# A change to a kernel

A Trainium2 kernel in raw Bass. Each change is traced through the code before it is run; then its result is given, and at the end why.

## The inputs

From the reference program:

~~~python
D_MODEL = 1024
BATCH = 1
SEQ = 256
DEPTH = 2
CHUNK = 64
Q_BLOCK = 128
EPS = 1e-6
N_EVEN = (DEPTH + 1) // 2
N_ODD = DEPTH // 2
A_HEADS = 8
A_NOPE = 64
A_ROPE = 32
A_V = 64
A_Q_LORA = 256
A_KV_LORA = 128
A_THETA = 10000.0
B_HEADS = 8
B_DH = 64
B_LEFT_CHUNKS = 8
B_BAND = B_LEFT_CHUNKS + 1
B_REL_CLIP = 128
EVEN_IN = A_Q_LORA + A_KV_LORA + A_ROPE + 3 * B_HEADS * B_DH
EVEN_MIX = A_HEADS * A_V + B_HEADS * B_DH
C_HEADS = 8
C_DH = 64
C_ROPE = C_DH // 4
ROPE_THETA = 500000.0
C_MIX = C_HEADS * 2 * C_DH
FF_DENSE = 2752
N_EXPERTS = 8
TOP_K = 2
FF_EXPERT = 3584
kernel_name = 'hybrid_mla_band_diffattn_moe_trunk'
_drawn_inputs = setup_inputs
def setup_inputs(seed: int = 0) -> dict:
    key = jax.random.key(seed)
    ks = iter(jax.random.split(key, 40))
    nrm = lambda shape, scale: jax.random.normal(next(ks), shape, jnp.float32) * scale
    gain = lambda shape: 1.0 + nrm(shape, 0.1)
    d = D_MODEL
    x = nrm((BATCH, SEQ, d), 1.0)
    positions = (jax.random.randint(next(ks), (BATCH, 1), 0, 8192, dtype=jnp.int32)
                 + jnp.arange(SEQ, dtype=jnp.int32)[None, :])
    return {
        'x': x,
        'positions': positions,
        'ev_norm_mix': gain((N_EVEN, d)),
        'ev_w_in': nrm((N_EVEN, d, EVEN_IN), d ** -0.5),
        'ev_g_cq': gain((N_EVEN, A_Q_LORA)),
        'ev_g_ckv': gain((N_EVEN, A_KV_LORA)),
        'ev_w_uq': nrm((N_EVEN, A_Q_LORA, A_HEADS, A_NOPE + A_ROPE), A_Q_LORA ** -0.5),
        'ev_w_ukv': nrm((N_EVEN, A_KV_LORA, A_HEADS, A_NOPE + A_V), A_KV_LORA ** -0.5),
        'ev_a_qnorm': gain((N_EVEN, A_NOPE + A_ROPE)),
        'ev_a_knorm': gain((N_EVEN, A_NOPE + A_ROPE)),
        'ev_b_qnorm': gain((N_EVEN, B_DH)),
        'ev_b_knorm': gain((N_EVEN, B_DH)),
        'ev_b_rel_bias': nrm((N_EVEN, B_HEADS, 2 * B_REL_CLIP + 1), 0.5),
        'ev_w_out': nrm((N_EVEN, EVEN_MIX, d), EVEN_MIX ** -0.5),
        'ev_norm_ff': gain((N_EVEN, d)),
        'ev_ff_gate': nrm((N_EVEN, d, FF_DENSE), d ** -0.5),
        'ev_ff_up': nrm((N_EVEN, d, FF_DENSE), d ** -0.5),
        'ev_ff_down': nrm((N_EVEN, FF_DENSE, d), FF_DENSE ** -0.5),
        'od_norm_mix': gain((N_ODD, d)),
        'od_w_qkv': nrm((N_ODD, d, 3 * C_MIX), d ** -0.5),
        'od_c_qnorm': gain((N_ODD, C_DH)),
        'od_c_knorm': gain((N_ODD, C_DH)),
        'od_lam_q1': nrm((N_ODD, C_DH), 0.1),
        'od_lam_k1': nrm((N_ODD, C_DH), 0.1),
        'od_lam_q2': nrm((N_ODD, C_DH), 0.1),
        'od_lam_k2': nrm((N_ODD, C_DH), 0.1),
        'od_c_subnorm': gain((N_ODD, 2 * C_DH)),
        'od_w_out': nrm((N_ODD, C_MIX, d), C_MIX ** -0.5),
        'od_norm_ff': gain((N_ODD, d)),
        'od_router': nrm((N_ODD, d, N_EXPERTS), d ** -0.5),
        'od_ex_gate': nrm((N_ODD, N_EXPERTS, d, FF_EXPERT), d ** -0.5),
        'od_ex_up': nrm((N_ODD, N_EXPERTS, d, FF_EXPERT), d ** -0.5),
        'od_ex_down': nrm((N_ODD, N_EXPERTS, FF_EXPERT, d), FF_EXPERT ** -0.5),
    }
def setup_inputs(seed=0):
    import zlib
    import numpy as np
    out = dict(_drawn_inputs(seed))
    spreads = {}
    factors = {'od_lam_k1': 8.0, 'od_lam_k2': 6.587}
    for name, (base, spread) in spreads.items():
        noise = np.random.default_rng([zlib.crc32(name.encode()), seed]).standard_normal(out[name].shape)
        drawn = base * np.exp(spread * noise) if base else spread * noise
        out[name] = __import__('jax').numpy.asarray(drawn.astype(out[name].dtype))
    for name, factor in factors.items():
        out[name] = (out[name] * factor).astype(out[name].dtype)
    return out
~~~

## The kernel

This version passes the check below. Parts that the changes do not touch are left out, as marked.

~~~python
import math
from contextlib import ExitStack
import numpy as np
import concourse.bass as bass
from concourse import mybir
F32 = mybir.dt.float32
F32R = mybir.dt.float32r
I32 = mybir.dt.int32
ALU = mybir.AluOpType
ACT = mybir.ActivationFunctionType
AX = mybir.AxisListType
P = 128
D = 1024
T = 256
TT = T // P
DC = D // P
CHUNK = 64
EPS = 1e-6
NEG = -1e30
A_HEADS, A_NOPE, A_ROPE, A_V, A_QL, A_KVL = 8, 64, 32, 64, 256, 128
A_QK = A_NOPE + A_ROPE
B_HEADS, B_DH, B_CLIP = 8, 64, 128
EVEN_IN = A_QL + A_KVL + A_ROPE + 3 * B_HEADS * B_DH
O_CKV = A_QL
O_KR = O_CKV + A_KVL
O_BQ = O_KR + A_ROPE
O_BK = O_BQ + B_HEADS * B_DH
O_BV = O_BK + B_HEADS * B_DH
C_HEADS, C_DH, C_ROPE = 8, 64, 16
C_MIX = C_HEADS * 2 * C_DH
# ... lines 31 to 34 left out
N = 512
RAW = 7
SPLIT = 3
UNIT = 2048
FCH = -(-FF // N)
FK = -(-FF // P)
ECH = FE // N
# ... lines 42 to 48 left out
G_AQ, G_AK, G_BQ, G_BK, G_CQ, G_CK, G_SUB = 35, 36, 37, 38, 39, 40, 41
G_ROWS = 42
# ... lines 51 to 83 left out
STREAM = weight_stream()
DENSE = len(STREAM)
EXPERT = expert_stream()
AT = {item: n for n, item in enumerate(STREAM)}
NARROW = 4
# ... lines 89 to 95 left out
    found = [m for m in range(max(0, n - RAW - NARROW), n) if raw_of(m) == raw_of(n)]
# ... lines 97 to 113 left out
def trunk(nc, w, out):
    with ExitStack() as ctx:
        ctx.enter_context(nc.allow_non_contiguous_dma(reason="short gain, position and router loads"))
        def sb(name, shape, dt=F32):
            return ctx.enter_context(nc.sbuf_tensor(name, shape, dt))
        def sem(name):
            return ctx.enter_context(nc.semaphore(name))
# ... lines 121 to 124 left out
        xT_hi = sb("xT_hi", [P, DC, T], F32R)
        xT_lo = sb("xT_lo", [P, DC, T], F32R)
        hT_hi = sb("hT_hi", [P, 4, T], F32R)
        hT_lo = sb("hT_lo", [P, 4, T], F32R)
        xs = sb("xs", [P, TT, D])
        ident = sb("ident", [P, P])
# ... lines 131 to 133 left out
        mask = sb("mask", [P, 384])
# ... lines 135 to 138 left out
        gcol = sb("gcol", [P, G_ROWS])
# ... lines 140 to 154 left out
        rs = sb("rs", [P, 80])
        negmax = sb("negmax", [P, 2 * C_HEADS, TT])
        psum_l = sb("psum_l", [P, 2 * C_HEADS, TT])
        rinv = sb("rinv", [P, 2 * C_HEADS, TT])
# ... lines 159 to 165 left out
        WORK = 13760
        with ExitStack() as dense_stage:
            work = dense_stage.enter_context(nc.sbuf_tensor("work", [P, WORK], F32))
# ... lines 169 to 179 left out
        def carve(base, at, *dims):
            n = math.prod(dims)
            assert at + n <= base.shape[1]
            v = base[:, at:at + n]
            names = "abc"[:len(dims)]
            if len(dims) == 1:
                return v
            return v.rearrange(f"p ({' '.join(names)}) -> p {' '.join(names)}",
                               **{k: d for k, d in zip(names[1:], dims[1:])})
        tail = raw[:, NARROW:RAW, :].rearrange("p a b -> p (a b)")
        u0 = carve(work, 0, TT, EVEN_IN)
        qa = carve(work, 3904, TT, A_HEADS * A_QK)
        kva = carve(work, 5440, TT, A_HEADS * (A_NOPE + A_V))
        ka = carve(work, 7488, TT, A_HEADS * A_QK)
        bias = carve(work, 9024, B_HEADS, T)
        S0 = 7
# ... lines 196 to 202 stand in the diff
        sq_b = carve(work, 11072, TT, 2 * B_HEADS * B_DH)
        sqa = carve(work, 11072, TT * A_HEADS, A_QK)
        sqk = carve(work, 11072 + 1536, TT, A_HEADS, A_NOPE)
# ... lines 206 to 213 left out
        u1 = carve(work, 0, TT, 3 * C_MIX)
# ... lines 215 to 219 left out
        pt1 = carve(work, C_MIX, 2, 384)
# ... lines 221 to 223 left out
        ps = ctx.enter_context(nc.psum_tensor("ps", [P, 8, N], F32))
# ... lines 225 to 240 left out
        unit_used = sem("unit_used")
# ... lines 242 to 248 left out
        rel_extended = sem("rel_extended")
        rel_stored = sem("rel_stored")
        bias_landed = sem("bias_landed")
# ... lines 252 to 271 left out
        proj_act = [sem("proj_act0"), sem("proj_act1")]
        proj_vec = [sem("proj_vec0"), sem("proj_vec1")]
        u_squared = sem("u_squared")
        u_sums = sem("u_sums")
        u_roots = sem("u_roots")
# ... lines 277 to 280 left out
        up_vec = sem("up_vec")
# ... lines 282 to 284 left out
        qk_normed = sem("qk_normed")
        qk_psum = sem("qk_psum")
        q_turned = sem("q_turned")
        k_turned = sem("k_turned")
        scores_psum = sem("scores_psum")
        max_ready = sem("max_ready")
        exp_done = sem("exp_done")
# ... lines 292 to 298 stand in the diff
        yT_psum = sem("yT_psum")
        yT_hi = sem("yT_hi")
        yT_ready = sem("yT_ready")
# ... lines 302 to 336 left out
        y_lo_ready = sem("y_lo_ready")
        y_psum = sem("y_psum")
# ... lines 339 to 345 stand in the diff
        def side(j):
            return slice(j % 2 * P, (j % 2 + 1) * P)
# ... lines 348 to 357 stand in the diff
        assert FF - (FCH - 1) * N <= 2 * P
        n_gains = 16
        n_rows = 9
        IN_J = -(-EVEN_IN // N)
# ... lines 362 to 364 left out
        def blocks(bank, n=4):
            return ps[:, bank, 0:n * P].rearrange("p (a b) -> p a b", b=P)
# ... lines 367 to 476 left out
        def _(act):
            chain = [0]
            def link(ins):
                chain[0] += 1
                ins.then_inc(act_chain, 1)
                act.wait_ge(act_chain, chain[0])
# ... lines 483 to 525 left out
            def norm_roots(k):
                act.wait_ge(act_chain, chain[0])
                act.activation(root[:, 2 * k:2 * k + TT], ssq[:, 2 * k:2 * k + TT], ACT.Sqrt,
                               scale=1.0 / D, bias=eps[:, 0:1]).then_inc(root_ready, 1)
            def project(kind, layer, u, total, chunks):
                for j in chunks:
                    a, m = cols(j, total)
                    n = AT[kind, j, 1]
                    split_to(n + SPLIT + 1 if kind != "in" else min(n + SPLIT + 1, AT["out0", 0, 0]))
                    if j == 0:
                        act.wait_ge(rstd_ready, 2 * layer + 1)
# ... lines 537 to 561 stand in the diff
            load_root_table()
            norm_part(0, 0)
# ... lines 564 to 588 left out
            for t in range(TT):
                for m, (a, n) in enumerate(((0, 512), (512, 256))):
                    act.activation(qa[:, t, a:a + n], ps[:, 2 * t + m, 0:n], ACT.Copy).then_inc(up_act, 1)
# ... lines 592 to 595 left out
            act.activation(sqk, kva.rearrange("p t (g d) -> p t g d", d=A_NOPE + A_V)[:, :, :, 0:A_NOPE],
                           ACT.Square).then_inc(a_squared, 1)
            split_to(AT["in", UP_AFTER, 0] + SPLIT + 1)
# ... lines 599 to 604 stand in the diff
            act.activation(sq_b, u0[:, :, O_BQ:O_BV], ACT.Square).then_inc(u_squared, 1)
            act.wait_ge(u_sums, 2)
            act.activation(rs[:, 48:80], ss[:, 48:80], ACT.Sqrt, scale=1.0 / B_DH, bias=eps[:, 0:1]).then_inc(u_roots, 1)
            project("in", 0, u0, EVEN_IN, range(UP_AFTER + 1, IN_J))
# ... lines 609 to 616 stand in the diff
            for i in range(A_HEADS + B_HEADS + TURN_LAG):
                if i in (4, 7, 10):
# ... lines 619 to 628 stand in the diff
            norm_square(1, 0)
            norm_part(6, 1)
# ... lines 631 to 635 left out
            for j in range(FCH + 1):
                for t in range(TT):
                    if j < FCH:
                        split_to(AT["gate", j, t] + SPLIT + 1)
                    if j >= 1:
                        m = cols(j - 1, FF)[1]
                        whole, s = m // P, TT * (j - 1) + t
                        bank = LAST_BANK if j == FCH and t == 1 else 3
# ... lines 644 to 668 left out
            for m in range(2):
                project("qkv", 1, u1, 3 * C_MIX, range(2 * m, 2 * m + 2))
                act.wait_ge(proj_vec[1], 2 * m + 2)
                act.wait_ge(proj_act[1], 2 * m + 2)
# ... lines 673 to 675 left out
                act.activation(part_groups(rs, m), part_groups(ss, m), ACT.Sqrt, scale=1.0 / C_DH, bias=eps[:, 0:1]).then_inc(u_roots, 1)
            project("qkv", 1, u1, 3 * C_MIX, range(4, QKV_J))
            for t in range(TT):
# ... lines 679 to 685 stand in the diff
                act.activation(half_heads(rs, half), half_heads(ss, half), ACT.Sqrt, scale=1.0 / (2 * C_DH), bias=eps[:, 0:1]).then_inc(o_roots, 1)
            for i in range(C_HEADS + TURN_LAG):
                if i < C_HEADS:
                    for m in range(2):
                        exponentials(2 * i + m, A_HEADS + B_HEADS + 2 * i + m, s1, (2 * i + m) % S1)
                if i == C_HEADS:
                    load_root_table()
# ... lines 693 to 704 stand in the diff
                act.wait_ge(landed[r], i * (16 * len(EXPERT) // RAW) + 16 * (DENSE_LANDINGS[r] + q // RAW + 1))
                act.wait_ge(unit_used, i * len(EXPERT) + DENSE + q - SPLIT + 1)
                act.activation(w_hi[:, (DENSE + q) % SPLIT, :], raw[:, r, :], ACT.Copy).then_inc(hi_ready, 1)
            def gathered_hi(p, half):
                act.wait_ge(gather_psum, 4 * p + 2 * half + 1)
                bank = GATHER_BANK[2 * half]
                act.activation(xT_hi[:, 4 * half:4 * half + 4, :], ps[:, bank:bank + 2, :].rearrange("p b (c n) -> p (b c) n", n=T),
                               ACT.Copy).then_inc(x_hi_ready, 1)
            def gathered_lo(p, half):
                act.wait_ge(gather_psum, 4 * p + 2 * half + 2)
                bank = GATHER_BANK[2 * half + 1]
# ... lines 716 to 812 left out
        def _(dve):
            chain = [0]
            def link(ins):
                chain[0] += 1
                ins.then_inc(vec_chain, 1)
                dve.wait_ge(vec_chain, chain[0])
# ... lines 819 to 885 left out
            def copy_out(kind, layer, u, total, j):
# ... lines 887 to 889 left out
                dve.wait_ge(unit_used, AT[kind, j, 1] + 1)
                dve.tensor_scalar(u[:, 1, a:a + m], ps[:, 5 + 2 * (j % 2), 0:m], rstd[:, 4 * layer + 1:4 * layer + 2], None,
                                  ALU.mult).then_inc(proj_vec[layer], 1)
            def rotate(x1, x2, cos, sin, tmp):
                dve.tensor_tensor(tmp[0], x1, cos, ALU.mult)
                dve.tensor_tensor(tmp[1], x2, sin, ALU.mult)
                dve.tensor_tensor(tmp[2], x2, cos, ALU.mult)
# ... lines 897 to 929 stand in the diff
            norm_scale(0, G_MIX0, 0, 0)
# ... lines 931 to 959 left out
            for part in (TURN_2, TURN_3):
                link(dve.scalar_tensor_tensor(out=trig[:, :, :, :], in0=turns[:, :, :, :], scalar=-part,
# ... lines 962 to 971 stand in the diff
                ins = dve.tensor_tensor(lamv[:, 2 * m, :], lamv[:, 2 * m, :], lamv[:, 2 * m + 1, :], ALU.mult)
# ... lines 973 to 986 left out
            for t in range(TT):
                dve.tensor_scalar(u0[:, t, 0:O_CKV], u0[:, t, 0:O_CKV], rs[:, t:t + 1], None, ALU.mult)
                dve.tensor_scalar(u0[:, t, O_CKV:O_KR], u0[:, t, O_CKV:O_KR], rs[:, 2 + t:3 + t], None, ALU.mult).then_inc(c_normed, 1)
# ... lines 990 to 992 left out
            for t in range(TT):
                dve.wait_ge(c_psum, t + 1)
                scale(4 + t, t, 3, G_C)
# ... lines 996 to 1006 stand in the diff
            split_to(AT["ukv", 0, 0] + SPLIT + 1)
            dve.wait_ge(a_squared, 1)
            dve.tensor_reduce(ss[:, 0:16], sqa[:, :, 0:A_NOPE], AX.X, ALU.add)
            dve.tensor_reduce(ss[:, 16:32].rearrange("p (t g) -> p t g", t=TT), sqk, AX.X, ALU.add)
            dve.tensor_reduce(ss[:, 32:48], sqa[:, :, A_NOPE:A_QK], AX.X, ALU.add).then_inc(a_sums, 1)
# ... lines 1012 to 1036 left out
            dve.tensor_copy(kh[:, :, :, A_NOPE:A_QK], kr.unsqueeze(2).to_broadcast([P, TT, A_HEADS, A_ROPE])).then_inc(qk_normed, 1)
            dve.wait_ge(u_squared, 2)
# ... lines 1039 to 1063 stand in the diff
            out0 = AT["out0", 0, 0]
            for u in range(A_HEADS + B_HEADS):
                if u in (6, 9, 12):
                    split_to(out0 + u // 3 - 1)
# ... lines 1068 to 1084 stand in the diff
            for j in range(FCH + 1):
                for t in range(TT):
                    if j < FCH:
                        split_to(AT["gate", j, t] + SPLIT + 1)
                    if j >= 1:
                        m = cols(j - 1, FF)[1]
                        whole, s = m // P, TT * (j - 1) + t
                        bank = LAST_BANK if j == FCH and t == 1 else 3
# ... lines 1093 to 1148 left out
            for i in range(C_HEADS + DIFF_LAG):
# ... lines 1150 to 1153 left out
                if i == C_HEADS // 2:
                    split_to(AT["out1", 0, 0] + 2)
# ... lines 1156 to 1162 stand in the diff
                dve.wait_ge(o_squared, half + 1)
                dve.tensor_reduce(half_heads(ss, half), squares, AX.X, ALU.add).then_inc(o_sums, 1)
                dve.wait_ge(o_roots, half + 1)
                link(dve.reciprocal(half_heads(rs, half), half_heads(rs, half)))
                r = half_heads(rs, half)
# ... lines 1168 to 1178 stand in the diff
                k = (DENSE + q) % SPLIT
                dve.tensor_tensor(w_lo[:, k, :], raw[:, raw_of(DENSE + q), :], w_hi[:, k, :].bitcast(F32),
                                  ALU.subtract).then_inc(lo_ready, 1)
# ... lines 1182 to 1365 left out
        def _(pe):
            def split(n):
                pe.wait_ge(lo_ready, n + 1)
                k = {"uq": 2, "ukv": 1, "out0": 2, "out1": 2, "down": 2}.get(STREAM[n][0], 4)
                m = pieces(n)[0][2] if len(pieces(n)) == 1 else 2 * D
                return [x[:, n % SPLIT, 0:m].rearrange("p (k n) -> p k n", k=k) for x in (w_hi, w_lo)]
            def product(out, x_hi, x_lo, hi, lo, start, stop):
                pe.matmul(out, x_hi, hi, start=start, stop=False)
                pe.matmul(out, x_hi, lo, start=False, stop=False)
                return pe.matmul(out, x_lo, hi, start=False, stop=stop)
# ... lines 1376 to 1385 left out
            def last_unit(stage, k, rows, x_hi, x_lo, hi, lo, stop):
                for f in range(4):
                    t, half = quarter(f)
                    tok, col = slice(t * P, (t + 1) * P), slice(half * N, (half + 1) * N)
                    for c, r in enumerate(rows):
                        ins = product(ps[:, 4 + TT * t + half, :], x_hi[0:r, c, tok], x_lo[0:r, c, tok], hi[0:r, c, col], lo[0:r, c, col],
                                      False, c == len(rows) - 1)
                    ins.then_inc(out_psum if f < 3 else unit_used, 1)
                    if f == 2:
                        norm_turn(k, 0)
                for f in range(1, 4):
                    norm_turn(k, f)
# ... lines 1398 to 1409 left out
            def project(layer, kind, total, k, chunks):
                for j in chunks:
                    m = cols(j, total)[1]
                    for u in range(2):
# ... lines 1414 to 1417 left out
                        for t in range(TT):
# ... lines 1419 to 1424 left out
                            tok = slice(t * P, (t + 1) * P)
# ... lines 1426 to 1438 left out
            def turn_heads(f, src, rows):
                if f % 12 >= 4:
                    pe.wait_ge(k_turned if f % 2 else q_turned, f // 2 - 1)
                for n in range(4):
# ... lines 1443 to 1500 stand in the diff
                        for n in range(4):
                            t, nn = divmod(n, 2)
                            tok, col = slice(t * P, (t + 1) * P), slice(nn * N, (nn + 1) * N)
                            ins = product(ps[:, 4 + n, :], xT_hi[:, k, tok], xT_lo[:, k, tok], hi[:, c, col], lo[:, c, col],
                                          k == 0, False)
                    ins.then_inc(unit_used, 1)
# ... lines 1507 to 1525 left out
            hi, lo = split(AT["ukv", 0, 0])
# ... lines 1527 to 1532 left out
            ins.then_inc(unit_used, 1)
            project(0, "in", EVEN_IN, 0, range(UP_AFTER, IN_J))
            pe.wait_ge(qk_normed, 1)
            for t in range(TT):
                for half in range(2):
# ... lines 1538 to 1569 stand in the diff
                for n in range(-(-m // P)):
# ... lines 1571 to 1573 left out
            for j in range(FCH + 1):
                for part, kind in enumerate(("gate", "up")):
                    for u in range(2):
                        if j < FCH:
                            m = cols(j, FF)[1]
                            hi, lo = split(AT[kind, j, u])
# ... lines 1580 to 1624 left out
            pe.wait_ge(q_turned, 10)
            pe.wait_ge(k_turned, 10)
            for i in range(C_HEADS + VALUE_LAG):
                if i < C_HEADS:
                    for m in range(2):
                        r = slice(m * C_DH, (m + 1) * C_DH)
                        scores(16 + 2 * i + m, lambda t: qtc[r, i, t * P:(t + 1) * P], lambda n: ktc[r, i, 0:n])
# ... lines 1632 to 1642 stand in the diff
                pe.wait_ge(hT_copied, f + 1)
                for c in range(4 * half, 4 * half + 4):
# ... lines 1645 to 1652 left out
            def gather(r, bank, width):
                part, half = (xg_hi, xg_lo)[r % 2], r // 2
                each = N // width
                for c in range(4):
                    at = slice(c % each * width, (c % each + 1) * width)
# ... lines 1658 to 1770 left out
        def _(pool):
            pool.wait_ge(rel_extended, 1)
            pool.dma_start(rel_scratch, rel[:, :]).then_inc(rel_stored, 16)
            pool.wait_ge(rel_stored, 16)
# ... lines 1775 to 1780 stand in the diff
        'ev_a_qnorm', 'ev_a_knorm', 'ev_b_qnorm', 'ev_b_knorm', 'ev_b_rel_bias', 'ev_w_out',
# ... lines 1782 to 1800 left out
~~~

## The check

Each version is built for the chip and then run in the instruction-level simulator with its race detector on. The run must end, and the outputs must be finite and agree with the reference within bounds. A version can fail by a data race, a semaphore race, a deadlock, NaN or inf, wrong values, a read of memory that it has not written, or a refusal by the build. The simulator fills memory that was never written with NaN and refuses most reads of bytes that still belong to an earlier tile.

## Change 1, to the kernel above

~~~diff
--- before.py
+++ after.py
@@ -196,7 +196,7 @@
         s0 = carve(work, 11072, S0, 384)
         qta, kta = carve(tail, 0, A_HEADS, T), carve(tail, 2048, A_HEADS, T)
         qtb, ktb = carve(tail, 4096, B_HEADS // 2, T), carve(tail, 5120, B_HEADS // 2, T)
-        pt0 = carve(work, 7488, 2, 384)
+        pt0 = carve(work, 7488, 4, 384)
         bias_rev = carve(tail, 0, B_HEADS, T)
         rel = carve(work, 5440, 384)[0:B_HEADS, :]
         sq_c = carve(work, 11072, TT, O_BQ)
@@ -292,7 +292,9 @@
         diff_done = sem("diff_done")
         p_psum = sem("p_psum")
         p_turned = sem("p_turned")
-        p_turned_mla = sem("p_turned_mla")
+        p_normed = sem("p_normed")
+        bias_scaled = sem("bias_scaled")
+        bias_masked = sem("bias_masked")
         pv_done = sem("pv_done")
         outputs_ready = sem("outputs_ready")
         y_ready = sem("y_ready")
@@ -339,7 +341,9 @@
         scatter_psum = sem("scatter_psum")
         scatter_read = sem("scatter_read")
         stored = sem("stored")
-        SCORE_BANKS = (0, 1, 6)
+        SCORE_BANKS = ((0, 1, 6) * 4 + (1, 6, 1, 6), (0, 1, 6) * 5 + (0,))
+        TURNED_BANK = (4, 5, 4, 0)
+        PAIRS_0 = (A_HEADS + B_HEADS) // 2
         DIFF_LAG, TURN_LAG, VALUE_LAG = 2, 3, 5
         def part_groups(x, m):
             return x[:, 0:TT * 2 * C_GROUPS].rearrange("p (t g) -> p t g", t=TT)[:, :, m * C_GROUPS:(m + 1) * C_GROUPS]
@@ -348,10 +352,14 @@
         def half_heads(x, half):
             return x[:, 0:TT * C_HEADS].rearrange("p (t g) -> p t g", t=TT)[:, :, half * C_HEADS // 2:(half + 1) * C_HEADS // 2]
         def score_bank(unit):
-            return SCORE_BANKS[unit % len(SCORE_BANKS)]
-        def output_bank(layer, n):
-            per, width = (2, 2 * C_DH) if layer else (4, A_V)
-            return 4 + n // per % 2, [t * per * width + n % per * width for t in range(TT)]
+            return SCORE_BANKS[unit // 16][unit % 16]
+        def score_before(unit):
+            found = [v for v in range(unit // 16 * 16, unit) if score_bank(v) == score_bank(unit)]
+            return found[-1] if found else None
+        def output_bank(n):
+            return 4 + n // 2 % 2, [t * 4 * C_DH + n % 2 * 2 * C_DH for t in range(TT)]
+        def turned_outputs(u):
+            return ps[:, TURNED_BANK[u], :].rearrange("p (a b) -> p a b", b=T)
         GATHER_BANK = (2, 0, 2, 0)
         FIRST_BANK = (2, 0, 4, 2)
         LAST_BANK = (4 * (FCH - 1) + 1) % 3
@@ -537,25 +545,33 @@
                     act.wait_ge(unit_used, n + 1)
                     act.activation(u[:, 0, a:a + m], ps[:, 4 + 2 * (j % 2), 0:m], ACT.Copy,
                                    scale=rstd[:, 4 * layer:4 * layer + 1]).then_inc(proj_act[layer], 1)
-            def turn_q(f, dst, rows, col):
+            def scale_bias():
+                act.wait_ge(bias_landed, 16 * B_HEADS)
+                last = bias_rev[:, 0, T - 1:T]
+                keys_first = bass.AP(last.tensor, last.offset, [[last.ap[0][0], P], [T, B_HEADS], [-1, T]])
+                act.activation(bias[:, :, :], keys_first, ACT.Copy, scale=B_DH ** 0.5).then_inc(bias_scaled, 1)
+            def turn_q(f, dst, rows, col, bank=None):
                 act.wait_ge(qk_psum, f + 1)
-                act.activation(dst, blocks(f % 4)[0:rows], ACT.Copy, scale=gcol[0:rows, col:col + 1]).then_inc(q_turned, 1)
+                act.activation(dst, blocks(f % 4 if bank is None else bank)[0:rows], ACT.Copy, scale=gcol[0:rows, col:col + 1]).then_inc(q_turned, 1)
             def exponentials(u, unit, s, slot):
                 act.wait_ge(max_ready, unit + 1)
                 act.activation(s[:, slot, 0:P], s[:, slot, 0:P], ACT.Exp, scale=-1.0,
                                bias=negmax[:, u, 0:1], accum_out=psum_l[:, u, 0:1])
                 act.activation(s[:, slot, P:384], s[:, slot, P:384], ACT.Exp, scale=-1.0,
                                bias=negmax[:, u, 1:2], accum_out=psum_l[:, u, 1:2]).then_inc(exp_done, 1)
-            def turn_p(head, pt):
+            def turn_p(head, pt, slots):
                 act.wait_ge(p_psum, head + 1)
-                if head >= 2:
-                    act.wait_ge(pv_done, head - 1)
-                act.activation(pt[:, head % 2, :], ps[:, 2 + head % 2, 0:384], ACT.Copy).then_inc(p_turned, 1)
-            def turn_y(layer, half):
+                if head >= slots:
+                    act.wait_ge(pv_done, head - slots + 1)
+                act.activation(pt[:, head % slots, :], ps[:, 2 + head % 2, 0:384], ACT.Copy).then_inc(p_turned, 1)
+            def heads_hi(u):
+                act.wait_ge(pv_done, 4 * u + 4)
+                act.activation(xT_hi[:, 2 * u:2 * u + 2, :], turned_outputs(u), ACT.Copy).then_inc(yT_hi, 1)
+            def turn_y(half):
                 for t in range(TT):
                     f = 2 * half + t
-                    act.wait_ge(yT_psum, 4 * layer + f + 1)
-                    scale = 1.0 if layer == 0 else gcol[:, G_SUB:G_SUB + 1]
+                    act.wait_ge(yT_psum, f + 1)
+                    scale = gcol[:, G_SUB:G_SUB + 1]
                     act.activation(xT_hi[:, 4 * half:4 * half + 4, t * P:(t + 1) * P], blocks(f), ACT.Copy,
                                    scale=scale).then_inc(yT_hi, 1)
             act.wait_ge(consts_ready, 1)
@@ -599,6 +615,7 @@
             act.wait_ge(a_sums, 1)
             act.activation(rs[:, 0:32], ss[:, 0:32], ACT.Sqrt, scale=1.0 / A_NOPE, bias=eps[:, 0:1])
             act.activation(rs[:, 32:48], ss[:, 32:48], ACT.Sqrt, scale=1.0 / A_ROPE, bias=eps[:, 0:1]).then_inc(a_roots, 1)
+            scale_bias()
             project("in", 0, u0, EVEN_IN, [UP_AFTER])
             act.wait_ge(proj_vec[0], UP_AFTER + 1)
             act.wait_ge(proj_act[0], UP_AFTER + 1)
@@ -609,8 +626,6 @@
             for t in range(TT):
                 for half in range(2):
                     turn_q(4 * t + 2 * half, qta[0:A_QK, 4 * half:4 * half + 4, t * P:(t + 1) * P], A_QK, G_AQ)
-            for t in range(TT):
-                turn_q(8 + 2 * t, qtb[:, :, t * P:(t + 1) * P], P, G_BQ)
             act.wait_ge(lam_sums, 1)
             act.activation(lams[:, 2:4], lams[:, 0:2], ACT.Exp).then_inc(lam_exps, 1)
             out0 = AT["out0", 0, 0]
@@ -619,10 +634,14 @@
                     split_to(out0 + i // 3)
                 if i < A_HEADS + B_HEADS:
                     exponentials(i, i, s0, i % S0)
-                if i >= A_HEADS + TURN_LAG:
-                    turn_p(i - TURN_LAG, pt0)
-            turn_y(0, 0)
-            turn_y(0, 1)
+                if i in (2, 3):
+                    t = i - 2
+                    turn_q(8 + 2 * t, qtb[:, :, t * P:(t + 1) * P], P, G_BQ, 4)
+                if i >= TURN_LAG:
+                    turn_p(i - TURN_LAG, pt0, 4)
+                if i in (8, 12, 16):
+                    heads_hi(i // 4 - 2)
+            heads_hi(3)
             split_to(WIDE_FROM + SPLIT - 1)
             load_root_table()
             norm_part(6, 0)
@@ -679,7 +698,7 @@
                 for half in range(2):
                     turn_q(12 + 4 * t + 2 * half, qtc[:, 4 * half:4 * half + 4, t * P:(t + 1) * P], P, G_CQ)
             def square_outputs(half):
-                act.wait_ge(outputs_ready, 4 + 2 * half + 2)
+                act.wait_ge(outputs_ready, 2 * half + 2)
                 act.activation(sqo[:, :, half * N:(half + 1) * N], xs[:, :, half * N:(half + 1) * N], ACT.Square).then_inc(o_squared, 1)
             def output_roots(half):
                 act.wait_ge(o_sums, half + 1)
@@ -693,12 +712,12 @@
                 if i == C_HEADS + 1:
                     square_outputs(0)
                 if i >= TURN_LAG:
-                    turn_p(A_HEADS + B_HEADS + i - TURN_LAG, pt1)
+                    turn_p(A_HEADS + B_HEADS + i - TURN_LAG, pt1, 2)
             output_roots(0)
-            turn_y(1, 0)
+            turn_y(0)
             square_outputs(1)
             output_roots(1)
-            turn_y(1, 1)
+            turn_y(1)
             split_to(DENSE)
             def split_unit(i, q):
                 r = raw_of(DENSE + q)
@@ -897,33 +916,35 @@
                 link(dve.tensor_tensor(tmp[3], x1, sin, ALU.mult))
                 dve.tensor_tensor(x1, tmp[0], tmp[1], ALU.subtract)
                 link(dve.tensor_tensor(x2, tmp[2], tmp[3], ALU.add))
-            def turn_k(f, dst, rows, col):
+            def turn_k(f, dst, rows, col, bank=None):
                 dve.wait_ge(qk_psum, f + 1)
-                dve.tensor_scalar(dst, blocks(f % 4)[0:rows], gcol[0:rows, col:col + 1], None, ALU.mult).then_inc(k_turned, 1)
+                dve.tensor_scalar(dst, blocks(f % 4 if bank is None else bank)[0:rows], gcol[0:rows, col:col + 1], None, ALU.mult).then_inc(k_turned, 1)
             def scores(u, unit, s, slot, factor, added, slot_head):
                 dve.wait_ge(scores_psum, unit + 1)
                 if slot_head is not None:
                     dve.wait_ge(p_psum, slot_head + 1)
                 for t, (a, n) in enumerate(((0, P), (P, T))):
-                    ins = dve.tensor_tensor_reduce(out=s[:, slot, a:a + n], in0=ps[:, score_bank(unit % 16), a:a + n], in1=added[t],
+                    ins = dve.tensor_tensor_reduce(out=s[:, slot, a:a + n], in0=ps[:, score_bank(unit), a:a + n], in1=added[t],
                                                    scale=-factor, scalar=3e38, op0=ALU.add, op1=ALU.min, accum_out=negmax[:, u, t:t + 1])
                 ins.then_inc(max_ready, 1)
-            def turn_p(head, pt):
-                dve.wait_ge(p_psum, head + 1)
-                if head >= 2:
-                    dve.wait_ge(pv_done, head - 1)
-                dve.tensor_copy(pt[:, head % 2, :], ps[:, 2 + head % 2, 0:384]).then_inc(p_turned_mla, 1)
-            def low_y(layer, half):
+            def normalize(head):
+                dve.wait_ge(exp_done, head + 1)
+                link(dve.reciprocal(rinv[:, head, :], psum_l[:, head, :]))
+                for t, (a, n) in enumerate(((0, P), (P, T))):
+                    p = s0[:, head % S0, a:a + n]
+                    ins = dve.tensor_scalar(p, p, rinv[:, head, t:t + 1], None, ALU.mult)
+                ins.then_inc(p_normed, 1)
+            def heads_lo(u):
+                dve.wait_ge(yT_hi, u + 1)
+                dve.tensor_tensor(xT_lo[:, 2 * u:2 * u + 2, :], turned_outputs(u), xT_hi[:, 2 * u:2 * u + 2, :].bitcast(F32),
+                                  ALU.subtract).then_inc(yT_ready, 1)
+            def low_y(half):
                 for t in range(TT):
                     f = 2 * half + t
                     v = (slice(None), slice(4 * half, 4 * half + 4), slice(t * P, (t + 1) * P))
-                    dve.wait_ge(yT_hi, 4 * layer + f + 1)
-                    if layer == 0:
-                        ins = dve.tensor_tensor(xT_lo[v], blocks(f), xT_hi[v].bitcast(F32), ALU.subtract)
-                    else:
-                        ins = dve.scalar_tensor_tensor(out=xT_lo[v], in0=blocks(f), scalar=gcol[:, G_SUB:G_SUB + 1],
-                                                       in1=xT_hi[v].bitcast(F32), op0=ALU.mult, op1=ALU.subtract)
-                    ins.then_inc(yT_ready, 1)
+                    dve.wait_ge(yT_hi, 4 + f + 1)
+                    dve.scalar_tensor_tensor(out=xT_lo[v], in0=blocks(f), scalar=gcol[:, G_SUB:G_SUB + 1],
+                                             in1=xT_hi[v].bitcast(F32), op0=ALU.mult, op1=ALU.subtract).then_inc(yT_ready, 1)
             dve.wait_ge(mix_turned, 1)
             dve.tensor_copy(gcol[:, 0:DC], ps[:, 7, 0:DC]).then_inc(mix_ready, 1)
             dve.wait_ge(mix_ready, 1)
@@ -962,10 +983,6 @@
                                               in1=trig[:, :, :, :], op0=ALU.mult, op1=ALU.add))
             link(dve.tensor_scalar(trig[:, 1, :, :], trig[:, 1, :, :], math.pi / 2, None, ALU.add))
             dve.tensor_scalar(turns[:, :, :, :], trig[:, :, :, :], PI_BELOW, -PI_BELOW, ALU.min, ALU.max).then_inc(angles_ready, 1)
-            st = bias_rev.ap[0][0]
-            def reversed_keys(head, first, n):
-                last = bias_rev[:, head, T - 1 - first:T - first]
-                return bass.AP(last.tensor, last.offset, [[st, P], [-1, n]])
             split_to(SPLIT)
             dve.wait_ge(rows_landed, 16 * n_rows)
             for m in range(2):
@@ -996,11 +1013,8 @@
             for t in range(TT):
                 low_part(4 + t, cT(hT_lo, t), cT(hT_hi, t), 3).then_inc(c_ready, 1)
             project("in", 0, u0, EVEN_IN, range(1, UP_AFTER))
-            dve.wait_ge(bias_landed, 16 * B_HEADS)
-            for head in range(B_HEADS):
-                dve.scalar_tensor_tensor(out=bias[:, head, :], in0=reversed_keys(head, 0, T), scalar=B_DH ** 0.5, in1=mask[:, P:384],
-                                         op0=ALU.mult, op1=ALU.add)
             dve.wait_ge(unit_used, AT["ukv", 0, 0] + 1)
+            dve.wait_ge(rel_stored, 16)
             for t in range(TT):
                 for m in range(2):
                     dve.tensor_copy(kva[:, t, m * N:(m + 1) * N], ps[:, 4 + 2 * t + m, :]).then_inc(up_vec, 1)
@@ -1039,25 +1053,22 @@
             dve.tensor_reduce(ss[:, 48:80].rearrange("p (t g) -> p t g", t=TT),
                               sq_b.rearrange("p t (g d) -> p t g d", d=B_DH), AX.X, ALU.add).then_inc(u_sums, 1)
             turn_mla_keys(0)
-            dve.wait_ge(u_roots, 2)
-            link(dve.reciprocal(rs[:, 48:80], rs[:, 48:80]))
-            for t in range(TT):
-                heads = u0[:, t, O_BQ:O_BV].rearrange("p (g d) -> p g d", d=B_DH)
-                ins = dve.tensor_tensor(heads, heads, rs[:, 48 + 16 * t:64 + 16 * t].unsqueeze(2).to_broadcast([P, 16, B_DH]), ALU.mult)
-            ins.then_inc(qk_normed, 1)
             turn_mla_keys(1)
             project("in", 0, u0, EVEN_IN, range(UP_AFTER + 1, IN_J))
-            for t in range(TT):
-                turn_k(8 + 2 * t + 1, ktb[:, :, t * P:(t + 1) * P], P, G_BK)
-            def head_outputs(layer, g):
-                per, width, step = (2, 2 * C_DH, 2) if layer else (4, A_V, 1)
+            def normalize_band():
+                dve.wait_ge(u_roots, 2)
+                link(dve.reciprocal(rs[:, 48:80], rs[:, 48:80]))
+                for t in range(TT):
+                    heads = u0[:, t, O_BQ:O_BV].rearrange("p (g d) -> p g d", d=B_DH)
+                    ins = dve.tensor_tensor(heads, heads, rs[:, 48 + 16 * t:64 + 16 * t].unsqueeze(2).to_broadcast([P, 16, B_DH]), ALU.mult)
+                ins.then_inc(qk_normed, 1)
+            def head_outputs(g):
+                per, width = 2, 2 * C_DH
                 first = g * per
-                dve.wait_ge(pv_done, 16 * layer + first + per)
-                if not layer:
-                    link(dve.reciprocal(rinv[:, first:first + per, :], psum_l[:, first:first + per, :]))
+                dve.wait_ge(pv_done, 16 + first + per)
                 n = per * width
-                r = rinv[:, first * step:(first + per) * step, :].rearrange("p (k s) t -> p s t k", s=step)[:, 0]
-                bank = output_bank(layer, first)[0]
+                r = rinv[:, first * 2:(first + per) * 2, :].rearrange("p (k s) t -> p s t k", s=2)[:, 0]
+                bank = output_bank(first)[0]
                 dve.tensor_tensor(xs[:, :, g * n:(g + 1) * n].rearrange("p t (k d) -> p t k d", d=width),
                                   ps[:, bank, 0:TT * n].rearrange("p (t k d) -> p t k d", t=TT, d=width),
                                   r.unsqueeze(3).to_broadcast([P, TT, per, width]), ALU.mult).then_inc(outputs_ready, 1)
@@ -1068,17 +1079,24 @@
                 if u < A_HEADS:
                     added, factor = (mask[:, 0:P], mask[:, P:384]), A_QK ** -0.5
                 else:
+                    if u == A_HEADS:
+                        dve.wait_ge(bias_masked, 1)
                     row = bias[:, u - A_HEADS, :]
                     added, factor = (row[:, P:T], row), B_DH ** -0.5
                 scores(u, u, s0, u % S0, factor, added, u - S0 if u >= S0 else None)
-                if TURN_LAG <= u < A_HEADS + TURN_LAG:
-                    turn_p(u - TURN_LAG, pt0)
-                if u in (10, 14):
-                    head_outputs(0, (u - 10) // 4)
-            for g in (2, 3):
-                head_outputs(0, g)
-            low_y(0, 0)
-            low_y(0, 1)
+                if u == 1:
+                    normalize_band()
+                if u >= DIFF_LAG:
+                    normalize(u - DIFF_LAG)
+                if u in (2, 3):
+                    t = u - 2
+                    turn_k(8 + 2 * t + 1, ktb[:, :, t * P:(t + 1) * P], P, G_BK, 5)
+                if u in (9, 13):
+                    heads_lo(u // 4 - 2)
+            for head in range(A_HEADS + B_HEADS - DIFF_LAG, A_HEADS + B_HEADS):
+                normalize(head)
+            heads_lo(2)
+            heads_lo(3)
             split_to(WIDE_FROM + 1)
             add_and_norm(0, AT["out0", 0, DC // 2 - 1], 1, G_FF0, 6)
             split_to(WIDE_FROM + SPLIT)
@@ -1156,7 +1174,7 @@
                 if i >= DIFF_LAG:
                     difference(i - DIFF_LAG)
                 if i in (7, 9):
-                    head_outputs(1, (i - 7) // 2)
+                    head_outputs((i - 7) // 2)
             def output_norm(half):
                 heads = xs[:, :, half * N:(half + 1) * N].rearrange("p t (g d) -> p t g d", d=2 * C_DH)
                 squares = sqo[:, :, half * N:(half + 1) * N].rearrange("p t (g d) -> p t g d", d=2 * C_DH)
@@ -1168,11 +1186,11 @@
                 dve.tensor_tensor(heads, heads, r.unsqueeze(3).to_broadcast([P, TT, C_HEADS // 2, 2 * C_DH]), ALU.mult).then_inc(y_ready, 1)
             output_norm(0)
             for g in (2, 3):
-                head_outputs(1, g)
-            low_y(1, 0)
+                head_outputs(g)
+            low_y(0)
             split_to(AT["out1", 0, 0] + 3)
             output_norm(1)
-            low_y(1, 1)
+            low_y(1)
             split_to(DENSE)
             def split_unit(i, q):
                 dve.wait_ge(hi_ready, i * len(EXPERT) + DENSE + q + 1)
@@ -1443,58 +1461,90 @@
                     ins = pe.transpose(ps[0:rows, f % 4, n * P:(n + 1) * P], src(n), ident[:, :])
                 ins.then_inc(qk_psum, 1)
             def scores(unit, q, k):
-                if unit % 16 >= len(SCORE_BANKS):
-                    pe.wait_ge(max_ready, unit - len(SCORE_BANKS) + 1)
-                b = score_bank(unit % 16)
+                if score_before(unit) is not None:
+                    pe.wait_ge(max_ready, score_before(unit) + 1)
+                b = score_bank(unit)
                 pe.matmul(ps[:, b, 0:P], q(0), k(P), start=True, stop=True)
                 pe.matmul(ps[:, b, P:384], q(1), k(T), start=True, stop=True).then_inc(scores_psum, 1)
-            def keep_busy(count):
+            def band_scores(first):
+                pe.wait_ge(max_ready, score_before(first + 1) + 1)
+                pair = (first - A_HEADS) // 2
+                for t, (a, n) in enumerate(((0, P), (P, T))):
+                    for m in range(2):
+                        r = slice(m * B_DH, (m + 1) * B_DH)
+                        ins = pe.matmul(ps[:, score_bank(first + m), a:a + n], qtb[r, pair, t * P:(t + 1) * P], ktb[r, pair, 0:n],
+                                        start=True, stop=True)
+                        if t == 1:
+                            ins.then_inc(scores_psum, 1)
+            def keep_busy(count, x):
                 for n in range(count):
-                    pe.matmul(ps[:, 7, :], xT_hi[:, n, 0:P], xT_hi[:, 0:2, :].rearrange("p c n -> p (c n)"), start=True, stop=True)
-            def wait_turned(head):
-                if head < A_HEADS:
-                    pe.wait_ge(p_turned_mla, head + 1)
-                else:
-                    pe.wait_ge(p_turned, head - A_HEADS + 1)
+                    pe.matmul(ps[:, 7, :], x[:, n, 0:P], x[:, 0:2, :].rearrange("p c n -> p (c n)"), start=True, stop=True)
             def turn_p(head, ready, count, s, slot):
                 pe.wait_ge(ready, count)
                 if head >= 2:
-                    wait_turned(head - 2)
+                    pe.wait_ge(p_turned, head - 1)
                 for n in range(3):
                     ins = pe.transpose(ps[:, 2 + head % 2, n * P:(n + 1) * P], s[:, slot, n * P:(n + 1) * P], ident[:, :])
                 ins.then_inc(p_psum, 1)
-            def weigh_values(layer, n, pt, v, width):
-                head = 16 * layer + n
-                bank, at = output_bank(layer, n)
-                per = 2 if layer else 4
-                wait_turned(head)
-                if n % per == 0 and n >= 2 * per:
-                    pe.wait_ge(outputs_ready, 4 * layer + n // per - 1)
+            def values_turned(c, v):
+                u = c // 2
+                pe.wait_ge(p_turned, 2 * c + 2)
+                if c == 0:
+                    pe.wait_ge(q_turned, 6)
+                if c == 2:
+                    pe.wait_ge(k_turned, 6)
+                if c == 4:
+                    pe.wait_ge(yT_ready, 1)
+                if c == 6:
+                    pe.wait_ge(max_ready, 10)
+                a = c % 2 * T
+                for t in range(TT):
+                    for m in range(2):
+                        p = pt0[:, (2 * c + m) % 4, :]
+                        rows = slice(m * A_V, (m + 1) * A_V)
+                        if t == 0:
+                            pe.matmul(ps[rows, TURNED_BANK[u], a:a + T], v(2 * c + m, 0), p[:, 0:T], start=True, stop=False)
+                        else:
+                            pe.matmul(ps[rows, TURNED_BANK[u], a + P:a + T], v(2 * c + m, 1), p[:, T:384], start=False, stop=True).then_inc(pv_done, 1)
+            def weigh_values(n, pt, v, width):
+                head = 16 + n
+                bank, at = output_bank(n)
+                pe.wait_ge(p_turned, head + 1)
+                if n % 2 == 0 and n >= 4:
+                    pe.wait_ge(outputs_ready, n // 2 - 1)
                 p = pt[:, head % 2, :]
                 out0, out1 = (ps[:, bank, a:a + width] for a in at)
                 pe.matmul(out0, p[:, 0:P], v(0), start=True, stop=True)
                 pe.matmul(out1, p[:, P:2 * P], v(0), start=True, stop=False)
                 pe.matmul(out1, p[:, 2 * P:384], v(1), start=False, stop=True).then_inc(pv_done, 1)
-            def out_projection(layer):
+            def heads_chunk(k):
+                u, c = divmod(k, 2)
+                if c == 0:
+                    pe.wait_ge(yT_ready, max(u + 1, 3))
+                hi, lo = split(AT["out0", 0, u])
+                for n in range(4):
+                    t, nn = divmod(n, 2)
+                    tok, col = slice(t * P, (t + 1) * P), slice(nn * N, (nn + 1) * N)
+                    ins = product(ps[:, 4 + n, :], xT_hi[:, k, tok], xT_lo[:, k, tok], hi[:, c, col], lo[:, c, col], k == 0, False)
+                if c:
+                    ins.then_inc(unit_used, 1)
+            def out_projection():
                 def turn(half):
-                    if layer:
-                        pe.wait_ge(y_ready, half + 1)
-                    else:
-                        pe.wait_ge(outputs_ready, 2 * half + 2)
+                    pe.wait_ge(y_ready, half + 1)
                     for t in range(TT):
                         for n in range(4):
                             c = 4 * half + n
                             ins = pe.transpose(ps[:, 2 * half + t, n * P:(n + 1) * P], xs[:, t, c * P:(c + 1) * P], ident[:, :])
                         ins.then_inc(yT_psum, 1)
                 turn(0)
-                pe.wait_ge(outputs_ready, 4 * layer + 4)
+                pe.wait_ge(outputs_ready, 4)
                 for u in range(DC // 2):
                     if u == 1:
                         turn(1)
-                    pe.wait_ge(yT_ready, 4 * layer + 2 * (u // 2) + 2)
-                    hi, lo = split(AT[f"out{layer}", 0, u])
+                    pe.wait_ge(yT_ready, 4 + 2 * (u // 2) + 2)
+                    hi, lo = split(AT["out1", 0, u])
                     if u == DC // 2 - 1:
-                        last_unit(2 * layer, 2 * layer + 1, (P, P), xT_hi[:, 2 * u:2 * u + 2, :], xT_lo[:, 2 * u:2 * u + 2, :], hi, lo, True)
+                        last_unit(2, 3, (P, P), xT_hi[:, 2 * u:2 * u + 2, :], xT_lo[:, 2 * u:2 * u + 2, :], hi, lo, True)
                         break
                     for c in range(2):
                         k = 2 * u + c
@@ -1538,32 +1588,55 @@
                     for m, src in enumerate((qa, ka)):
                         turn_heads(4 * t + 2 * half + m,
                                    lambda n: src[:, t, (4 * half + n) * A_QK:(4 * half + n + 1) * A_QK], A_QK)
-            pe.wait_ge(qk_normed, 2)
-            for t in range(TT):
+            def turn_band(t):
+                if t:
+                    pe.wait_ge(q_turned, 5)
+                    pe.wait_ge(k_turned, 5)
                 for m, first in enumerate((O_BQ, O_BK)):
-                    turn_heads(8 + 2 * t + m, lambda n: u0[:, t, first + n * P:first + (n + 1) * P], P)
-            pe.wait_ge(q_turned, 6)
-            pe.wait_ge(k_turned, 6)
-            heads = A_HEADS + B_HEADS
-            for i in range(heads + VALUE_LAG):
-                if i < A_HEADS:
-                    scores(i, lambda t: qta[0:A_QK, i, t * P:(t + 1) * P], lambda n: kta[0:A_QK, i, 0:n])
-                elif i < heads:
-                    pair, m = divmod(i - A_HEADS, 2)
-                    r = slice(m * B_DH, (m + 1) * B_DH)
-                    scores(i, lambda t: qtb[r, pair, t * P:(t + 1) * P], lambda n: ktb[r, pair, 0:n])
-                if TURN_LAG <= i < heads + TURN_LAG:
-                    n = i - TURN_LAG
-                    turn_p(n, exp_done, n + 1, s0, n % S0)
-                keep_busy(2)
-                if i >= VALUE_LAG:
-                    n = i - VALUE_LAG
-                    if n < A_HEADS:
-                        weigh_values(0, n, pt0, lambda t: kva[:, t, n * P + A_NOPE:(n + 1) * P], A_V)
-                    else:
-                        c = O_BV + (n - A_HEADS) * B_DH
-                        weigh_values(0, n, pt0, lambda t: u0[:, t, c:c + B_DH], B_DH)
-            out_projection(0)
+                    for n in range(4):
+                        ins = pe.transpose(ps[:, 4 + m, n * P:(n + 1) * P], u0[:, t, first + n * P:first + (n + 1) * P], ident[:, :])
+                    ins.then_inc(qk_psum, 1)
+            def value(head, t):
+                if head < A_HEADS:
+                    return kva[:, t, head * P + A_NOPE:(head + 1) * P]
+                a = O_BV + (head - A_HEADS) * B_DH
+                return u0[:, t, a:a + B_DH]
+            pe.wait_ge(q_turned, 4)
+            pe.wait_ge(k_turned, 4)
+            pe.wait_ge(proj_act[0], IN_J)
+            for i in range(PAIRS_0 + 2):
+                if i < A_HEADS // 2:
+                    for head in (2 * i, 2 * i + 1):
+                        scores(head, lambda t: qta[0:A_QK, head, t * P:(t + 1) * P], lambda n: kta[0:A_QK, head, 0:n])
+                elif i < PAIRS_0:
+                    if i == A_HEADS // 2:
+                        pe.wait_ge(q_turned, 6)
+                        pe.wait_ge(k_turned, 6)
+                    band_scores(2 * i)
+                if i == 2:
+                    turn_band(1)
+                for head in (2 * i - 3, 2 * i - 2):
+                    if 0 <= head < A_HEADS + B_HEADS:
+                        turn_p(head, p_normed, head + 1, s0, head % S0)
+                if i == 1:
+                    pe.wait_ge(qk_normed, 2)
+                    turn_band(0)
+                if i == 2:
+                    pe.wait_ge(proj_vec[0], IN_J)
+                if i == PAIRS_0:
+                    values_turned(i - 2, value)
+                    heads_chunk(0)
+                elif i > PAIRS_0:
+                    heads_chunk(1)
+                    values_turned(i - 2, value)
+                elif i >= 2:
+                    keep_busy(2, hT_hi)
+                    values_turned(i - 2, value)
+            for k in range(2, DC - 2):
+                heads_chunk(k)
+            pe.wait_ge(yT_ready, 4)
+            hi, lo = split(AT["out0", 0, DC // 2 - 1])
+            last_unit(0, 1, (P, P), xT_hi[:, DC - 2:DC, :], xT_lo[:, DC - 2:DC, :], hi, lo, True)
             def turn_hidden(j, t, bank):
                 m = cols(j, FF)[1]
                 pe.wait_ge(ff_prod, TT * j + t + 1)
@@ -1632,11 +1705,11 @@
                 if TURN_LAG <= i < C_HEADS + TURN_LAG:
                     n = i - TURN_LAG
                     turn_p(16 + n, diff_done, n + 1, s1, 2 * n % S1)
-                keep_busy(2)
+                keep_busy(2, xT_hi)
                 if i >= VALUE_LAG:
                     n = i - VALUE_LAG
-                    weigh_values(1, n, pt1, lambda t: u1[:, t, 2 * C_MIX + n * P:2 * C_MIX + (n + 1) * P], 2 * C_DH)
-            out_projection(1)
+                    weigh_values(n, pt1, lambda t: u1[:, t, 2 * C_MIX + n * P:2 * C_MIX + (n + 1) * P], 2 * C_DH)
+            out_projection()
             pe.wait_ge(router_ready, 1)
             for f in range(4):
                 t, half = quarter(f)
@@ -1775,6 +1848,8 @@
             for head in range(B_HEADS):
                 shifted = bass.AP(rel_scratch.tensor, head * 384 + 1, [[1, P], [1, T]])
                 pool.dma_start(bias_rev[:, head, :], shifted).then_inc(bias_landed, 16)
+            pool.wait_ge(bias_scaled, 1)
+            pool.memset(bias[0:CHUNK, :, T - CHUNK:T], NEG).then_inc(bias_masked, 1)
             pool.wait_ge(unit_used, AT["out1", 0, 0] + 1)
             pool.dma_start(gain_ff[:, :], w["od_norm_ff"][0].partition_broadcast(P)).then_inc(gain_ff_landed, 16)
 _INS = ['x', 'positions', 'ev_norm_mix', 'ev_w_in', 'ev_g_cq', 'ev_g_ckv', 'ev_w_uq', 'ev_w_ukv',
~~~

### Trace

1. Hunks in order.
   - `pt0` grows from 2 to 4 slots of 384.
   - Semaphores: `p_turned_mla` goes; `p_normed`, `bias_scaled` and `bias_masked` come.
   - `SCORE_BANKS` is per layer; `TURNED_BANK`, `PAIRS_0`, `score_before` and `turned_outputs` are new.
   - ACT: `scale_bias`, `turn_q` with a bank, `turn_p` with a slot count, `heads_hi`; layer 0's `turn_y` goes.
   - ACT's band `turn_q` moves into the loop.
   - DVE: `normalize`, `heads_lo` and `normalize_band` come; layer 0's `head_outputs`, `turn_p` and `low_y` go. The bias build goes, and a `rel_stored` wait replaces `bias_landed`.
   - PE: `band_scores`, `values_turned`, `heads_chunk` and a pair loop; `keep_busy` takes an operand.
   - Pool: a memset of `bias`.

2. `pt0` space. 7488 + 4*384 = 9024, exactly where `bias` starts. The range equals that of `ka` (2*768 = 1536). Does ACT overwrite `ka` early? Its first write waits for `p_psum` 1, which PE raises after the `ka` transposes; the Trainium skill says matmuls complete in program order. Closed.

3. Bias. `scale_bias` waits `bias_landed` 128 (8 DMAs of 16, the full count) and reads head stride T, key step -1, from element T-1. The old mask term becomes `memset(bias[0:CHUNK, :, T - CHUNK:T], NEG)`. Query tile 1, partitions 0..63, loses keys 192..255. Tile 0 reads `row[:, P:T]`, so the same 64 columns mask keys 64..127. Both are the chunk rule, and the 9-chunk band covers all 256 tokens. Order: ACT → `bias_scaled` → Pool → `bias_masked` → DVE at `u == A_HEADS`. `bias_rev` occupies tail 0..2048; its next tenant `qta` is written by ACT behind its own `act.wait_ge(proj_act[0], UP_AFTER + 1)`, which counts an increment ACT makes after `scale_bias`, and `kta` starts at 2048.

4. The removed wait. `rel` shares 5440 with `kva`. Did `bias_landed` protect the rel store's read? `dve.wait_ge(rel_stored, 16)` stands before the `kva` copies and waits for that DMA's full completion. That closes it.

5. Bank handover from the projections. `IN_J` is 4; chunk 3 uses banks 6 (ACT) and 7 (DVE), chunk 2 uses 4 and 5. PE waits `q_turned` 4, `k_turned` 4 (banks 0..3) and `proj_act[0]` 4 (banks 4, 6) before scores. Bank 5 is taken by `turn_band(0)` after `qk_normed` 2, which DVE raises after all its copy-outs. Bank 7 and the last V columns come after `proj_vec[0]` 4 at i = 2.

6. First trips, for deadlock.
   - PE i=0 issues scores 0, 1. At i=1 it issues 2 (bank 6) and 3 (bank 0, `max_ready` 1), then head 0's transpose on `p_normed` 1.
   - DVE u=0, 1 score, then `normalize_band` on `u_roots` 2, already raised before ACT's loop. At u=2 it scores, normalizes head 0 (`exp_done` 1), then waits `qk_psum` 10.
   - PE has what it needs: head 0's transpose, then `turn_band(0)` raises 9 and 10.
   - DVE u=3 waits 12. PE i=2 issues 4, 5, and `turn_band(1)` waits `q_turned` 5 and `k_turned` 5, both given by the f=8 and f=9 copies. It then raises 11, 12.
   - Head 2's transpose needs `p_normed` 3 (DVE u=4, unit 4 issued) and `p_turned` 1 (ACT i=3). The chain advances.

7. Middle trip. PE i=4: units 8 (bank 6) and 9 (bank 0). The wait is for unit 6, `max_ready` 7, which also covers unit 5 on bank 6. DVE u=9 waits `yT_hi` 1 in `heads_lo(0)`. ACT gives it at i=8 after `turn_p(5)`: `p_psum` 6 comes from PE i=4, and `pv_done` 2 from pair 0. `heads_hi(0)` wants `pv_done` 4, pair 1 at PE i=3. No cycle. At u=13, ACT i=12 needs `p_psum` 10 (PE i=6) and `pv_done` 8 (PE i=5); PE i=6 needs `p_normed` 11, from u=12. This also advances.

8. Last trips. Units 12..15 use banks 1, 6, 1, 6; the wait for unit 15 is `max_ready` 14, which covers unit 12 on bank 1. PE i=8 transposes 13, 14 on `p_normed` 15, from DVE after its loop. `heads_chunk(0)` waits `yT_ready` 3: `heads_lo(2)` needs ACT i=16, whose `pv_done` 12 comes from PE i=7. i=9 transposes 15, runs chunk 1, then pair 7; `heads_hi(3)` gets `pv_done` 16. The fourth out0 unit is split after `heads_hi(3)` and `heads_lo(3)`, whose inputs PE has already issued.

9. Turned value banks. Bank 4 for c=0 waits `q_turned` 6, bank 5 for c=2 waits `k_turned` 6, bank 4 again for c=4 waits `yT_ready` 1. Bank 0 for c=6 waits `max_ready` 10; unit 9 is its last score. `heads_chunk` opens banks 4..7 only at `yT_ready` 3, after every score and the readers of u=0..2.

10. Does `start=True` damage a neighbour? The skill says it clears bits over the bank and the written quadrants. m=0 writes partitions 0..63, m=1 64..127: separate quadrants. c=1 clears c=0's bits, but c=0 has finished and its data remain. The t=1 matmul adds into columns a+128..a+256, whose bits its own start matmul set. Block 0 and 1 of `p` are keys 0..127 against both query tiles, and block 2 is keys 128..255 against tile 1, so the sum is right and lands as feature chunk c.

11. Row tiles. `band_scores` interleaves partitions 0..63 and 64..127, different row tiles; the skill forbids these one bank at once. Its bank pairs are (6,0), (1,6), (1,6), (1,6), always distinct.

12. Slots and operands. `s0` slot reuse waits `p_psum` u-6; the normalize reads `rinv` after `link`. `pt0` slot reuse waits `pv_done` head-3. `keep_busy` now reads `hT_hi` chunks 0, 1, written for the latent projections that PE already consumed; `xT_hi` is being rewritten, so the switch avoids an overlap. `heads_lo` has one PSUM input.

13. Counts into layer 1. `yT_hi` and `yT_ready` stand at 4, matching `4 + f + 1` and the PE wait. `outputs_ready` and `yT_psum` start at 0, matching the new numbers. `p_turned` stands at 16, matching `head + 1` for head 16. Layer 1's score banks repeat the old cycle. `unit_used` still rises once per out0 unit.

14. Weighing. No step leaves a fault. The riskiest access is bank 4 and bank 0 reuse by `values_turned`, closed by `pe.wait_ge(yT_ready, 1)` and `pe.wait_ge(max_ready, 10)`. Some omitted lines might still depend on layer 0's old outputs in `xs`, but no printed line does. The forecast is that it passes.

Verdict before the run: it passes the check (chance of passing: 83 in 100).

### Result

The version passed the check. It also gave the right result on a Trainium2 chip.

## Why change 1 passed

A near version failed with a data race:

~~~text
RaceCondition: Single-core race (core 0)
WRITE(work) without proper synchronization with prior op READ(work) that updates rel_stored to 16, but this WRITE only waited on rel_stored >= 0. The prior op is SDMA packets on SWDGE queue 0 (qPoolDynamic) engines 0,1,2,3,4,5,6,7 (#0 on engine 0).
Prior Instruction I-14487 :  PL DMACopy wait:S[rel_extended]>=1 out=[dt.float32@rel_scratch_set:[[384, 8], [1, 384]]] in=[dt.float32@work_set+5440:[[13760, 8], [1, 384]]] queue=qPoolDynamic mode=Copy oob_is_err=True cce_op=AluOpType.bypass single_packet=False ant_dge_precooked=False  update:S[rel_stored]+=16
[cut]
~~~

From that version to this one:

~~~diff
--- before.py
+++ after.py
@@ -1015,4 +1015,5 @@
             project("in", 0, u0, EVEN_IN, range(1, UP_AFTER))
             dve.wait_ge(unit_used, AT["ukv", 0, 0] + 1)
+            dve.wait_ge(rel_stored, 16)
             for t in range(TT):
                 for m in range(2):
~~~

The easiest place to break was the first `kva` copy. `rel` is `carve(work, 5440, 384)[0:B_HEADS, :]` and `kva` is `carve(work, 5440, TT, ...)`, so both start at element 5440 of `work`. Pool's `pool.dma_start(rel_scratch, rel[:, :]).then_inc(rel_stored, 16)` reads those bytes. The change removes DVE's `dve.wait_ge(bias_landed, 16 * B_HEADS)` along with the bias build. That wait had covered the read indirectly: Pool waits `rel_stored` 16 before it issues the loads that raise `bias_landed`. ACT's new wait in `scale_bias` does not order DVE's copies, as it comes after `a_sums`, which DVE raises after those copies.

`dve.wait_ge(rel_stored, 16)` before `dve.tensor_copy(kva[...])` restores the order directly. The near version lacks just this line, and its message names the pair's read: I-14487, the store from `work_set+5440` that updates `rel_stored` to 16, against a WRITE to `work` that waited only on `rel_stored >= 0`. The writing instruction is cut from the message; it is likely the first `kva` copy.

The deciding rule, from the message and the DMA page of the Trainium skill: a compute instruction may overwrite a DMA's source only once its engine knows that DMA complete, for example by a wait that covers its completion increment of 16.

The trace in hindsight. The forecast was right. Step 4 decided it: it asked whether the removed `bias_landed` wait had guarded the `rel` read and closed it with the `rel_stored` wait, the line the near version lacks. Step 5's banks are printed for the readers (`4 + 2 * (j % 2)` on ACT, `5 + 2 * (j % 2)` on DVE), though PE's lines of `project` that write them are left out; step 12 rested on left-out readers of `hT_hi`. The result settles, for the simulator, the doubts on bank reuse in step 9, the deadlock walks in steps 6 to 8 and the left-out users of `xs` in step 14; the separate chip run gave the right result.

To carry over. When a change removes an engine's wait, list every earlier access it covered indirectly, such as a DMA still reading bytes that the engine next overwrites under another carved name, and find the line that now orders each.
